# A change to a kernel

A Trainium2 kernel in raw Bass. Each change is traced through the code before it is run; then its result is given, and at the end why.

## The inputs

From the reference program:

~~~python
D_MODEL = 1024
BATCH = 1
SEQ = 512
DEPTH = 1
SG_WIDTH = 512
SG_GROUPS = 8
SG_GROUP_DIM = SG_WIDTH // SG_GROUPS
CHUNK = 128
CV_WIDTH = 512
CV_KERNEL = 31
SB_HEADS = 8
SB_HEAD_DIM = 64
SB_WIDTH = SB_HEADS * SB_HEAD_DIM
Q_BLOCK = 128
N_BRANCH = 3
D_FF = 2816
FFN_KERNEL = 3
IN_COLS = 2 * SG_WIDTH + 2 * CV_WIDTH + 3 * SB_WIDTH + N_BRANCH * D_MODEL
EPS = 1e-6
D_RNN = 1024
N_RNN_BLOCKS = 8
RNN_BLOCK = D_RNN // N_RNN_BLOCKS
CONV_WIDTH = 4
LRU_C = 8.0
HEAD_DIM = 64
N_Q_HEADS = 16
N_KV_HEADS = 4
Q_PER_KV = N_Q_HEADS // N_KV_HEADS
D_ATTN = N_Q_HEADS * HEAD_DIM
D_KV = N_KV_HEADS * HEAD_DIM
WINDOW = 128
BLOCK = 128
ROPE_DIM = HEAD_DIM // 4
ROPE_THETA = 500000.0
NORM_EPS = 1e-6
OFF_RNN_X = 0
OFF_RNN_G = OFF_RNN_X + D_RNN
OFF_Q = OFF_RNN_G + D_RNN
OFF_K = OFF_Q + D_ATTN
OFF_V = OFF_K + D_KV
OFF_ATTN_G = OFF_V + D_KV
OFF_MERGE_R = OFF_ATTN_G + D_ATTN
OFF_MERGE_A = OFF_MERGE_R + D_MODEL
D_IN = OFF_MERGE_A + D_MODEL
_drawn_inputs = setup_inputs
def setup_inputs(seed=0):
    out = dict(first_inputs(seed))
    for name, value in second_inputs(seed + 1).items():
        if name != "x":
            out[name + "_2"] = value
    return out
def setup_inputs(seed=0):
    import zlib
    import numpy as np
    out = dict(_drawn_inputs(seed))
    spreads = {}
    factors = {'sg_ln_g': 4.952,
     'sg_ln_b': 4.713,
     'cv_ln_g': 2.93,
     'cv_ln_b': 3.515,
     'q_norm_g': 7.554,
     'k_norm_g': 7.9,
     'norm_g_2': 8.0,
     'conv_b_2': 5.558,
     'lru_b_a_2': 42.343,
     'lru_b_x_2': 35.286,
     'attn_sinks_2': 38.72,
     'final_norm_g_2': 8.086}
    for name, (base, spread) in spreads.items():
        noise = np.random.default_rng([zlib.crc32(name.encode()), seed]).standard_normal(out[name].shape)
        drawn = base * np.exp(spread * noise) if base else spread * noise
        out[name] = __import__('jax').numpy.asarray(drawn.astype(out[name].dtype))
    for name, factor in factors.items():
        out[name] = (out[name] * factor).astype(out[name].dtype)
    return out
~~~

## The kernel

This version passes the check below. Parts that the changes do not touch are left out, as marked.

~~~python
import math
from contextlib import ExitStack
import concourse.bass as bass
from concourse import mybir
F32 = mybir.dt.float32
F32R = mybir.dt.float32r
ALU = mybir.AluOpType
ACT = mybir.ActivationFunctionType
AX = mybir.AxisListType
P = 128
SEQ = 512
TT = SEQ // P
D = 1024
KD = D // P
W = 512
KW = W // P
CHUNK = 128
CVK = 31
HEADS = 8
DH = 64
D_FF = 2816
NF = D_FF // P
FFK = 3
EPS = 1e-6
BIG = 1e30
RNN_TAPS = 4
# ... lines 27 to 41 left out
U_GA = U_G + 12
U_GR = U_GA + 8
U_H = U_GR + 16
# ... lines 45 to 51 stand in the diff
DR_E = DR_D + KD
DR_F = DR_E + 2 * NF
DR_G = DR_F + KD
# ... lines 55 to 58 left out
V_CVW = 0
V_QKG = V_CVW + CVK * KW
V_FW = [128, 128 + NF * 2, 256]
V_CW2 = V_FW[1] + NF * 2
V_LN1 = V_CW2 + RNN_TAPS * KD
V_FB = V_FW[2] + NF * 2
V_BG = V_FB + NF * 2
V_LN2 = V_BG + 3 * KD
V_NG2 = V_LN2 + KD
V_CVB = 384
V_CLG = V_CVB + KW
V_CLB = V_CLG + KW
V_CB2 = V_CLB + KW
V_BA = V_CB2 + KD
V_BX = V_BA + KD
V_LAM = V_BX + KD
V_END = V_LAM + KD
assert V_LN1 + KD == 256 and V_NG2 + KD == 384
S_RTOK = 0
S_SP8 = 4
S_QKS = 16
S_LN = 80
# ... lines 81 to 87 stand in the diff
    if U_C <= n < U_D:
        return "M" if (n - U_C) % 6 < 4 else "T"
    if U_F <= n < U_G - 4:
# ... lines 91 to 94 left out
def program(nc, x, ln1_g, w_in, b_gate, sg_ln_g, sg_ln_b, sg_w, sg_b, w_a_out, cv_w, cv_b, cv_ln_g,
            cv_ln_b, w_b_out, q_norm_g, k_norm_g, w_c_out, w_out, ln2_g, w_up, ffn_conv_w,
            ffn_conv_b, w_down, norm_g_2, w_in_2, conv_w_2, conv_b_2, lru_w_a_2, lru_b_a_2,
            lru_w_x_2, lru_b_x_2, lru_lambda_2, attn_sinks_2, w_rnn_out_2, w_attn_out_2, w_o_2,
            final_norm_g_2, rope, out):
    base = (nc.sbuf_base + 31) // 32 * 32
    def at(name, shape, dt, kb):
        size = 4 * math.prod(shape[1:])
        assert base + int(kb * 1024) + size <= 229344, name
        return nc.alloc_sbuf_tensor_at(name, shape, dt, offset=base + int(kb * 1024))
    with ExitStack() as ctx:
# ... lines 106 to 108 left out
        XH = at("XH", [P, KD, SEQ], F32R, 48)
        XL = at("XL", [P, KD, SEQ], F32R, 64)
        IDENT = at("IDENT", [P, P], F32, 80)
        NTRI = at("NTRI", [P, P], F32, 80.5)
        NONE_ = at("NONES", [P, P], F32, 81)
        ONES = at("ONES", [P, P], F32, 81.5)
        MSTR = at("MSTR", [P, 2, P], F32, 82)
        MMIN = at("MMIN", [P, 2, P], F32, 83)
        VEC = at("VEC", [P, 512], F32, 84)
        RBC = at("RBC", [P, SEQ], F32, 86)
        SGB = at("SGB", [P, KW, P], F32, 88)
        SMALL = at("SMALL", [P, 256], F32, 90)
        SS = at("SS", [P, SEQ], F32, 91)
        SQ = at("SQ", [P, SEQ], F32, 93)
        MINC = at("MINC", [P, P], F32, 95)
        SINK = at("SINK", [P, 16], F32, 95.5)
        ROPE = at("ROPE", [P, TT, 16], F32, 95.5625)
        XTOK = at("XTOK", [P, TT, D], F32, 96)
# ... lines 127 to 132 stand in the diff
        TG1 = at("TG1", [P, SEQ], F32, 144)
        CPAD = at("CPAD", [P, KW, 544], F32, 146)
        CACC = at("CACC", [P, KW, SEQ], F32, 155)
        UU = at("UU", [P, KW, SEQ], F32, 163)
        ATT = at("ATT", [P, KW, SEQ], F32, 171)
# ... lines 138 to 143 left out
        ROWS = at("ROWS", [P, 4, P], F32, 195)
# ... lines 145 to 188 left out
        PS = ctx.enter_context(nc.psum_tensor("PS", [P, 8, 512], F32))
        XSCR = nc.dram_tensor("x_channel_major", [P, KD * SEQ], F32, kind="Internal").ap()
        def sem(name):
            return ctx.enter_context(nc.semaphore(name))
        landed = [sem("landed0"), sem("landed1")]
        x_in = [sem(f"x_in{t}") for t in range(TT)]
        vec_in, bc_in, sgw_in = sem("vec_in"), sem("bc_in"), sem("sgw_in")
# ... lines 196 to 198 left out
        consts = sem("consts")
        ss_added = sem("ss_added")
        ss_clear = sem("ss_clear")
        hi_done, lo_done = sem("hi_done"), sem("lo_done")
# ... lines 203 to 208 stand in the diff
        stat_done, ms_ready, rt_ready, r_ready = (sem("stat_done"), sem("ms_ready"),
                                                  sem("rt_ready"), sem("r_ready"))
# ... lines 211 to 261 left out
        def col(c, n=1):
            return VEC[:, c:c + n]
# ... lines 264 to 301 left out
                    yield rows(w_o_2, r0, 4, c * 512, 512)
        block = ctx.enter_context(nc.Block())
# ... lines 304 to 313 stand in the diff
                  .then_inc(landed[p % 2], 16)
                if p == 2:
                    sp.dma_start(SGW[:], sg_w[0].rearrange("g t s -> t g s")).then_inc(sgw_in, 16)
                    sp.dma_start(SGLN[:, 0, :], sg_ln_g[0].partition_broadcast(P)).then_inc(bc_in, 16)
                    sp.dma_start(SGLN[:, 1, :], sg_ln_b[0].partition_broadcast(P)).then_inc(bc_in, 16)
                    for g in range(8):
                        sp.dma_start(SGB[g % 2 * DH:(g % 2 + 1) * DH, g // 2, :],
                                      sg_b[0, g].partition_broadcast(DH)).then_inc(bc_in, 16)
# ... lines 322 to 328 stand in the diff
                    sp.wait_ge(sc_done, HEADS)
                    sp.dma_start(X1[:].rearrange("p k s -> p (k s)"), XSCR).then_inc(xres_in, 16)
                if p == U_GR // 2 + 1:
                    sp.wait_ge(q2t_ready, KD + KVH)
                    sp.dma_start(LRUW[:, 0:KD, :], lru_w_a_2[0].rearrange("n c d -> c n d"))\
                      .then_inc(lruw_in, 16)
                    sp.dma_start(LRUW[:, KD:, :], lru_w_x_2[0].rearrange("n c d -> c n d"))\
                      .then_inc(lruw_in, 16)
                if p == U_G // 2 + 4:
                    sp.wait_ge(drained, DR_G)
                    sp.dma_start(XSCR, X1[:].rearrange("p k s -> p (k s)")).then_inc(x1_out, 16)
                if p == U_H // 2 + 12:
                    sp.wait_ge(x1_out, 16)
                    sp.wait_ge(pv_read, 16)
                    sp.dma_start(XRES[:].rearrange("p k s -> p (k s)"), XSCR).then_inc(x1_in, 16)
                if p == U_H // 2 + 2:
                    sp.wait_ge(bd_done, KD)
                    sp.dma_start(FG[:], final_norm_g_2.partition_broadcast(P)).then_inc(fg_in, 16)
            for t in range(TT):
                sp.wait_ge(fin_ready, t + 1)
                sp.dma_start(out.rearrange("o (t p) d -> p (o t) d", p=P)[:, t, :], XT2[:, t, :])\
                  .then_inc(stored, 16)
            sp.wait_ge(stored, 16 * TT)
        @block.gpsimd
        def _(pool):
            n = 0
            def mask(t, fill, in_value, pattern, base, mult, op):
# ... lines 356 to 358 left out
                pool.wait_ge(gchain, n)
                pool.affine_select(out=t, in_=t, compare_op=op, fill=fill, base=base,
# ... lines 361 to 367 stand in the diff
            mask(MSTR[:], 0.0, 1.0, [[0, 2], [1, P]], 0, -1, ALU.is_gt)
            mask(MMIN[:], -BIG, BIG, [[0, 2], [1, P]], 0, -1, ALU.is_gt)
# ... lines 370 to 385 stand in the diff
            squares(2)
            pool.wait_ge(unit_done, U_G)
# ... lines 388 to 391 left out
            pool.affine_select(out=AM[:, 1, :], in_=AM[:, 1, :], compare_op=ALU.is_gt, fill=-BIG,
                               base=0, pattern=[[1, P]], channel_multiplier=-1).then_inc(consts, 1)
            pool.affine_select(out=AM[:, 2, :], in_=AM[:, 2, :], compare_op=ALU.is_ge, fill=-BIG,
                               base=0, pattern=[[-1, P]], channel_multiplier=1).then_inc(consts, 1)
            pool.memset(K2T[:, :, 0:P], 0.0).then_inc(consts, 1)
            pool.memset(UP2[:, :, 0:4], 0.0).then_inc(consts, 1)
# ... lines 398 to 403 left out
            for j in range(33):
# ... lines 405 to 420 left out
                if q == 3 and 0 < m <= KD // 2:
                    for c in (2 * m - 2, 2 * m - 1):
                        pool.wait_ge(yg_ready, m)
                        pool.wait_ge(h_ready, c + 1)
                        pool.tensor_tensor(YR[:, c, :], YR[:, c, :], GT[:, c % 4, :], ALU.mult)\
# ... lines 426 to 458 stand in the diff
                ins.then_inc(schain, 1)
                ns += 1
                act.wait_ge(schain, ns)
            def hi(n, i=0):
                act.wait_ge(landed[n // 2 % 2], 16 * (n // 4 + 1) + 16 * i)
                if n >= 4:
                    act.wait_ge(unit_done, n - 3 + 4 * i)
                act.activation(ring(WH, n), staged(n), ACT.Copy).then_inc(hi_done, 1)
            def feed(e, k, src, g, dr):
# ... lines 468 to 492 stand in the diff
                    if 4 * j + t > 0:
                        act.wait_ge(qk_red, 4 * j + t)
                    act.activation(TG1[:], QK[:, j, t, :], ACT.Square).then_inc(qk_sq, 1)
                if n == U_B - 4:
                    act.wait_ge(qk_ms, 1)
                    act.activation(SMALL[:, S_QKS:S_QKS + 64], SMALL[:, S_QKS:S_QKS + 64], ACT.Sqrt)\
                       .then_inc(qk_rt, 1)
                if j == 2:
                    act.wait_ge(drained, DR_A + 8 + t + 1)
# ... lines 502 to 504 left out
            act.activation(SMALL[:, S_LN + 40:S_LN + 44], SMALL[:, S_LN + 40:S_LN + 44], ACT.Sqrt)\
               .then_inc(vg_sd, 1)
            for i in range(12):
                hi(U_B + i + 4)
                if i in (0, 1):
                    if i == 0:
                        act.wait_ge(xscr_out, 16)
                        act.wait_ge(vec_ready, 3)
                    for c in range(KW):
                        act.wait_ge(qkt_t, 4 * i + c + 1)
                        act.activation(QKT[:, i, c, :], PS[:, 2 + c, :], ACT.Copy,
                                       scale=col(V_QKG + i)).then_inc(qkt_ready, 1)
# ... lines 517 to 539 left out
            for b in range(3):
                if b == 0:
                    act.wait_ge(tg_used, 8)
                    act.wait_ge(av_done, HEADS)
                    src = UU
                elif b == 1:
                    act.wait_ge(att_read, HEADS)
                    src = ATT
                for q in range(2):
                    for r in range(6):
# ... lines 550 to 553 left out
                        if b < 2 and q == 0 and r == 0:
                            if b:
                                act.wait_ge(unit_done, n)
                            act.activation(BH[:], src[:], ACT.Copy).then_inc(bh_ready, 1)
                        if b == 1 and q == 1 and r == 3:
                            for c in range(KW):
# ... lines 560 to 562 left out
                                act.activation(TG1[:], CACC[:, c, :], ACT.Square).then_inc(c_sq, 1)
# ... lines 564 to 659 left out
            def window_exp(w):
                buf, c0 = S2[w % 2], S_ATT + 20 * (w % 2)
                act.wait_ge(s2_max, w + 1)
                for par in range(2):
                    for idx in range(2):
                        j = 2 * par + idx
                        act.activation(buf[:, par, idx, :], buf[:, par, idx, :], ACT.Exp,
                                       bias=SMALL[:, c0 + 4 + j:c0 + 5 + j],
                                       accum_out=SMALL[:, c0 + 12 + j:c0 + 13 + j])\
# ... lines 669 to 718 left out
            def merge_high(m):
                act.wait_ge(merged2, m + 1)
                act.activation(M2H[:, m, :], MERG2[:, m, :], ACT.Copy).then_inc(m2h_ready, 1)
            act.wait_ge(consts, 13)
# ... lines 723 to 765 left out
            for t in range(TT):
                act.wait_ge(x2t_t, t + 1)
                act.activation(XT2[:, t, :], PS[:, 4 + 2 * (t % 2):6 + 2 * (t % 2), :]
                               .rearrange("p b c -> p (b c)"), ACT.Copy).then_inc(x2t_ready, 1)
            for i in range(4):
                hi(U_O + i + 4)
            for c in range(2):
                for t in range(TT):
# ... lines 774 to 777 left out
                    act.activation(SQF[:, 0:512], XT2[:, t, c * 512:c * 512 + 512], ACT.Square,
                                   accum_out=SMALL[:, z:z + 1]).then_inc(fin_sq, 1)
                    if c:
                        act.wait_ge(fin_ms, t + 1)
                        act.activation(SMALL[:, S_FIN + t:S_FIN + t + 1],
                                       SMALL[:, S_FIN + t:S_FIN + t + 1], ACT.Sqrt).then_inc(fin_sd, 1)
        @block.vector
        def _(dve):
            nv = 0
            def link(ins):
                nonlocal nv
                ins.then_inc(vchain, 1)
                nv += 1
                dve.wait_ge(vchain, nv)
            def lo(n, i=0):
                dve.wait_ge(hi_done, n + 1 + 4 * i)
# ... lines 794 to 838 stand in the diff
                    dst = (QK[:, 0, t, :], QK[:, 1, t, :], VSG[:, t, :], VATT[:, t, :])[j]
                    dve.tensor_scalar(dst, PS[:, 4 * (j % 2) + t, :], rtok(t), None, ALU.mult)\
                       .then_inc(drained, 1)
                if 0 <= j < 2:
                    dve.wait_ge(qk_sq, 4 * j + t + 1)
                    dve.tensor_reduce(SMALL[:, S_QKS + 8 * (4 * j + t):S_QKS + 8 * (4 * j + t) + 8],
                                      TG1[:].rearrange("p (h d) -> p h d", d=DH), AX.X, ALU.add)\
                       .then_inc(qk_red, 1)
                if n == U_B - 5:
                    dve.wait_ge(qk_red, 8)
                    dve.tensor_scalar(ssq, ssq, 1.0 / DH, EPS, ALU.mult, ALU.add).then_inc(qk_ms, 1)
# ... lines 850 to 859 left out
                if n == U_B:
# ... lines 861 to 867 left out
                    for tt in range(TT):
                        dve.bn_aggr(SMALL[:, S_LN + 24 + 2 * tt:S_LN + 26 + 2 * tt],
                                    SMALL[:, S_LN + 6 * tt:S_LN + 6 * tt + 6]).then_inc(vchain, 1)
# ... lines 871 to 887 left out
            def taps(k):
                nonlocal taps_done
                for _ in range(k):
# ... lines 891 to 899 left out
                    else:
                        dve.wait_ge(c_tap, taps_done - 1)
                        ins = dve.scalar_tensor_tensor(
# ... lines 903 to 979 left out
            for b in range(3):
                for q in range(2):
                    for r in range(6):
# ... lines 983 to 992 left out
                        if r == 5:
                            for m in range(4):
                                mm = 4 * q + m
                                dve.wait_ge(gs_ready, 8 * b + 4 * q + m + 1)
                                dst = MERG[:, mm, :] if b == 0 else TMPY[:]
                                if b == 2 and mm:
                                    dve.wait_ge(merged, mm)
                                dve.tensor_tensor(dst, PS[:, 4 + m, :], GS[:, m, :], ALU.mult)\
                                   .then_inc(drained, 1)
                                if b:
                                    dve.wait_ge(drained, DR_C + 16 * b + 8 * q + 4 + m + 1)
                                    ins = dve.tensor_tensor(MERG[:, mm, :], MERG[:, mm, :], TMPY[:],
# ... lines 1005 to 1009 left out
                        if b < 2 and q == 0 and r == 0:
                            src = (UU, ATT)[b]
# ... lines 1012 to 1015 left out
                        if b == 1 and q == 1 and r == 1:
# ... lines 1017 to 1020 left out
                            dve.tensor_tensor(TG1[:], TG1[:], TG0[:], ALU.add).then_inc(c_sum, 1)
# ... lines 1022 to 1027 left out
                        if b == 1 and q == 1 and r == 3:
                            for c in range(KW):
                                dve.wait_ge(c_sq, c + 1)
                                if c:
                                    dve.wait_ge(c_ssum, c)
                                    ins = dve.tensor_tensor(TG0[:], TG0[:], TG1[:], ALU.add)
# ... lines 1034 to 1051 left out
            for m in range(4):
# ... lines 1053 to 1060 left out
                dve.tensor_tensor(MERG[:, 4 + m, :], MERG[:, 4 + m, :], TMPY[:], ALU.add)\
# ... lines 1062 to 1065 left out
            lo(U_D + 2)
            lo(U_D + 3)
            dve.wait_ge(xres_in, 16)
            for m in range(KD):
                dve.wait_ge(unit_done, U_D + m + 1)
                dve.tensor_tensor(X1[:, m, :], PS[:, m % 4, :], X1[:, m, :], ALU.add)\
                   .then_inc(drained, 1)
                dve.wait_ge(drained, DR_D + m + 1)
# ... lines 1074 to 1080 stand in the diff
                dve.wait_ge(y_first, 4 * f0 + r + 1 + 4 * i)
                dve.scalar_tensor_tensor(YB[:, r, :], UPB[:, r, 3:515], VEC[:, bass.ds(V_FW[1] + c, 1)],
                                         YB[:, r, :], ALU.mult, ALU.add).then_inc(y_tap, 1)
                dve.wait_ge(y_tap, 4 * f0 + r + 1 + 4 * i)
                dve.scalar_tensor_tensor(YB[:, r, :], UPB[:, r, 2:514], VEC[:, bass.ds(V_FW[0] + c, 1)],
                                         YB[:, r, :], ALU.mult, ALU.add).then_inc(y_conv, 1)
            def up_body(i, f0, last):
                for r in range(4):
                    dve.wait_ge(unit_done, U_E + 4 * f0 + r + 1 + 4 * i)
                    dve.tensor_tensor(UPB[:, r, 4:516], PS[:, r, :], RBC[:], ALU.mult)\
# ... lines 1091 to 1108 left out
            def ff_lo(kk, i=0):
                dve.wait_ge(fh_ready, kk + 1 + 2 * i)
                dve.tensor_tensor(FL[:, kk % 2], GF[:, bass.ds(2 * kk + 4 * i, 2), :],
                                  FH[:, kk % 2].bitcast(F32), ALU.subtract).then_inc(fl_ready, 1)
# ... lines 1113 to 1125 left out
            for m in range(KD):
# ... lines 1127 to 1130 left out
                dve.tensor_tensor(X1[:, m, :], PS[:, (m + 4) % 8, :], X1[:, m, :], ALU.add)\
                   .then_inc(drained, 1)
                if m in (3, 4):
                    lo(U_G + m - 3)
                dve.wait_ge(drained, DR_F + m + 1)
                feed(2, m, X1, V_NG2)
            lo(U_G + 2)
            lo(U_G + 3)
            for j in range(3):
                for t in range(TT):
                    if j == 0:
# ... lines 1142 to 1148 stand in the diff
                    if j < 2:
                        dve.tensor_scalar(Q2[:, t, 512 * j:512 * j + 512], PS[:, 4 - 4 * j + t, :], rtok(t),
                                          DH ** -0.5, ALU.mult, ALU.mult).then_inc(drained, 1)
                    else:
                        dve.tensor_scalar(KDUP[:, t, :, 0:DH],
                                          PS[:, 4 + t, 0:256].rearrange("p (g d) -> p g d", d=DH),
# ... lines 1155 to 1157 left out
                    if j == 0:
                        lo(U_G + t + 8)
                    if j == 1:
                        lo(U_G + t + 12)
            dve.wait_ge(drained, DR_G + 12)
            for v, nh in ((Q2[:].rearrange("p t (h d) -> p t h d", d=DH), 16),
# ... lines 1164 to 1175 left out
                dve.tensor_tensor(a, r_[0], r_[1], ALU.subtract).then_inc(rope_ready, 1)
                dve.tensor_tensor(b2, r_[2], r_[3], ALU.add).then_inc(rope_ready, 1)
            dve.wait_ge(rope_ready, 4)
            dve.tensor_copy(KDUP[:, :, :, DH:], KDUP[:, :, :, 0:DH]).then_inc(rope_ready, 1)
            for m in range(KD):
                dve.wait_ge(unit_done, U_GA + m + 1)
                dve.tensor_tensor(YA[:, m, :], PS[:, m % 2, :], RBC[:], ALU.mult).then_inc(drained, 1)
# ... lines 1183 to 1191 left out
            def window_max(w):
# ... lines 1193 to 1198 left out
                for par in range(2):
                    dve.tensor_tensor(buf[:, par].rearrange("p i (b c) -> p i b c", b=2),
                                      PS[:, 6 + par, :].rearrange("p (i b c) -> p i b c", i=2, b=2),
                                      mask.unsqueeze(1).broadcast_to([P, 2, 2, P]),
                                      ALU.add).then_inc(s2_mask, 1)
# ... lines 1204 to 1211 left out
            def window_rcp(w):
                dve.wait_ge(s2_exp, 5 * w + 5)
                link(dve.tensor_tensor(att(w, 16), att(w, 12), att(w, 8), ALU.add))
                dve.reciprocal(att(w, 16), att(w, 16)).then_inc(s2_rcp, 1)
            def rec_conv(c):
                dve.wait_ge(uc_first, c + 1)
                for j in (2, 1, 0):
                    ins = dve.scalar_tensor_tensor(
# ... lines 1220 to 1250 left out
            def drain(j):
# ... lines 1252 to 1267 left out
                else:
                    mm = 4 * (h // 8 % 2) + h % 4
# ... lines 1270 to 1320 left out
            for t in range(TT):
                dve.wait_ge(x2t_ready, t + 1)
                v = XT2[:, t, 0:512]
                dve.tensor_tensor(v, PS[:, t, :], v, ALU.add).then_inc(drained, 1)
            dve.wait_ge(fg_in, 16)
            for t in range(TT):
                dve.wait_ge(out_done, t + 1)
                v = XT2[:, t, 512:1024]
                dve.tensor_tensor(v, PS[:, 4 + t, :], v, ALU.add).then_inc(drained, 1)
# ... lines 1330 to 1332 left out
                dve.tensor_scalar(s_, s_, 1.0 / D, EPS, ALU.mult, ALU.add).then_inc(fin_ms, 1)
# ... lines 1334 to 1338 left out
        def _(pe):
            def mm(out_, lhsT, rhs, start, stop):
                return pe.matmul(out_, lhsT, rhs, start=start, stop=stop, skip_group_check=True)
# ... lines 1342 to 1367 left out
            def tm_unit(n, u, bank0, xh, xl, ready=None, free=None):
                unit(n)
                wh, wl = ring(WH, n), ring(WL, n)
                for t in range(TT):
                    if u == 0 and free:
                        free(t)
                    for k in range(2):
                        kk = 2 * u + k
                        if ready and t == 0:
                            ready(kk)
                        ts = slice(t * P, (t + 1) * P)
                        last = split_mm(PS[:, bank0 + t, :], xh[:, kk, ts], xl[:, kk, ts],
                                        wh[:, k, :], wl[:, k, :], kk == 0, kk == KD - 1)
# ... lines 1381 to 1391 stand in the diff
                    last = mm(PS[:, b, t:t + 1], SS[:, t * P:(t + 1) * P], ONES[:, 0:1], True, True)
                last.then_inc(stat_done, 1)
# ... lines 1394 to 1421 stand in the diff
                return PS[:, b0 + c0 // 512, c0 % 512:c0 % 512 + n]
            for i in range(12):
                pe.wait_ge(drained, DR_B + i - 1 if i >= 2 else DR_A + 8 + i + 1)
                cm_unit(U_B + i, i % 2, XH, XL)
                if i == 0:
                    pe.wait_ge(drained, DR_B)
                if i < 2:
                    pe.wait_ge(qk_ready, 4 * i + 4)
                    for c in range(KW):
                        if i:
                            pe.wait_ge(qkt_ready, c + 1)
                        for t in range(TT):
                            last = tr(PS[:, 2 + c, t * P:(t + 1) * P], QK[:, i, t, c * P:(c + 1) * P])
# ... lines 1435 to 1460 left out
                if 0 <= h < HEADS:
                    if h == 0:
                        pe.wait_ge(qkt_ready, 8)
                        pe.wait_ge(consts, 8)
# ... lines 1465 to 1485 left out
            def branch(b, i, ln):
                n0 = U_C + 12 * b
                for q in range(2):
                    for r in range(4):
# ... lines 1490 to 1494 left out
                        if ln == 1 and q == 1 and r == 2:
                            pe.wait_ge(c_sum, 1)
                            pe.wait_ge(drained, DR_C + 24)
                            mm(PS[:, 4, :], ONES[:], TG1[:], True, True).then_inc(c_mean, 1)
                        if ln == 1 and q == 1 and r == 3:
                            pe.wait_ge(c_cent, KW)
                        if ln == 2 and q == 0 and r == 0:
                            pe.wait_ge(c_ssum, KW)
                            pe.wait_ge(drained, DR_C + 32)
                            mm(PS[:, 5, :], ONES[:], TG0[:], True, True).then_inc(c_var, 1)
# ... lines 1505 to 1537 left out
            def up_body(f0, i, first):
                for r in range(4):
                    pe.wait_ge(drained, DR_E + 4 * f0 - 4 + r + 1 + 4 * i)
                    cm_unit(U_E + 4 * f0 + r, r, XH, XL, 4 * i, x_parts(1) if first and r == 0 else None)
                    if first and r == 0:
                        stats(1)
# ... lines 1544 to 1546 left out
            def down_body(kk, i, start, stop):
                pe.wait_ge(fh_ready, kk + 1 + i)
                pe.wait_ge(fl_ready, kk + 1 + i)
# ... lines 1550 to 1556 stand in the diff
                    wh, wl = ring(WH, n), ring(WL, n)
                    for m in range(4):
                        for k in range(2):
# ... lines 1560 to 1583 left out
                        last.then_inc(down_done, 1)
            for j in range(3):
# ... lines 1586 to 1592 stand in the diff
                        pe.wait_ge(drained, DR_G)
                        stats(2)
            for i in range(KD + 1):
                if i < KD:
                    pe.wait_ge(drained, DR_GA - 1 + i if i >= 2 else DR_G + 8)
                    cm_unit(U_GA + i, i % 2, XH, XL)
# ... lines 1599 to 1614 left out
            def block_diagonal(c):
# ... lines 1616 to 1621 left out
                mm(PS[:, 3, :], LRUW[:, KD + c, :], UC[c % 2][:], True, True).then_inc(bd_done, 1)
            def window_scores(w):
                g, nb = divmod(w, TT)
                if w == 0:
                    pe.wait_ge(q2t_ready, KD + KVH)
                    pe.wait_ge(consts, 13)
# ... lines 1628 to 1705 left out
            for t in range(TT):
                for u in range(4):
# ... lines 1708 to 1710 left out
                    for k in range(2):
                        kk, ts = 2 * u + k, slice(t * P, (t + 1) * P)
# ... lines 1713 to 1740 left out
~~~

## The check

Each version is built for the chip and then run in the instruction-level simulator with its race detector on. The run must end, and the outputs must be finite and agree with the reference within bounds. A version can fail by a data race, a semaphore race, a deadlock, NaN or inf, wrong values, a read of memory that it has not written, or a refusal by the build. The simulator fills memory that was never written with NaN and refuses most reads of bytes that still belong to an earlier tile.

## Change 1, to the kernel above

~~~diff
--- before.py
+++ after.py
@@ -45,7 +45,7 @@
 U_O = U_H + 32
 U_END = U_O + 8
 BRANCHES = (0, 2, 1)
-DR_A = KD
+DR_A = 0
 DR_B = DR_A + 16
 DR_C = DR_B + 12
 DR_D = DR_C + 48
@@ -81,7 +81,7 @@
 S_ATT = 140
 S_FIN = 200
 S_NSP8 = 220
-N_VEC = 21
+N_VEC = 20
 def unit_kind(n):
     if n < U_B or U_G <= n < U_GA or n >= U_O:
         return "T"
@@ -127,6 +127,10 @@
         QK = at("QK", [P, 2, TT, W], F32, 96)
         MERG = at("MERG", [P, KD, SEQ], F32, 96)
         XCM = at("XCM", [P, KD, SEQ], F32, 112)
+        XG = at("XG", [P, KD, SEQ], F32, 155)
+        SQX = at("SQX", [P, D], F32, 175)
+        LNR = at("LNR", [P, P], F32, 179)
+        LNG = at("LNG", [P, KD], F32, 179.5)
         QKT = at("QKT", [P, 2, KW, SEQ], F32, 112)
         VATT = at("VATT", [P, TT, W], F32, 128)
         VSG = at("VSG", [P, TT, W], F32, 136)
@@ -203,6 +207,12 @@
         unit_done = sem("unit_done")
         drained = sem("drained")
         xt_done = sem("xt_done")
+        ln_clear, ln_in, ln_t, lng_ready = sem("ln_clear"), sem("ln_in"), sem("ln_t"), sem("lng_ready")
+        xcm_done, xg_done, xh_tok, xl_tok = (sem("xcm_done"), sem("xg_done"), sem("xh_tok"),
+                                             sem("xl_tok"))
+        sq_tok, ms_tok, rt_tok, rt_diag, rb_done = (sem("sq_tok"), sem("ms_tok"), sem("rt_tok"),
+                                                    sem("rt_diag"), sem("rb_done"))
+        rb_ready = sem("rb_ready")
         vec_t, vec_ready = sem("vec_t"), sem("vec_ready")
         wt_t, wt_ready = sem("wt_t"), sem("wt_ready")
         xh_ready, xl_ready, sq_ready = sem("xh_ready"), sem("xl_ready"), sem("sq_ready")
@@ -304,10 +314,40 @@
         @block.sync
         def _(sp):
             xt = x.rearrange("o (t p) d -> p (o t) d", p=P)
-            for t in range(TT):
+            def vec_rows(c, src):
+                n, r = src.shape[0], c
+                assert r // P == (r + n - 1) // P
+                sp.dma_start(ROWS[r % P:r % P + n, r // P, :], src).then_inc(vec_in, 16)
+            def r128(v):
+                return v.rearrange("(n p) -> n p", p=P)
+            def dma_vectors():
+                for j in range(2):
+                    vec_rows(V_FW[j], r128(ffn_conv_w[0, j]))
+                vec_rows(V_CW2, conv_w_2[0].rearrange("j (n p) -> (j n) p", p=P))
+                vec_rows(V_CVW, cv_w[0].rearrange("j (n p) -> (j n) p", p=P))
+                for i, g in enumerate((q_norm_g, k_norm_g)):
+                    for h in range(2):
+                        sp.dma_start(ROWS[V_QKG + i:V_QKG + i + 1, 0, h * DH:(h + 1) * DH], g)\
+                          .then_inc(vec_in, 16)
+                vec_rows(V_FW[2], r128(ffn_conv_w[0, 2]))
+                vec_rows(V_FB, r128(ffn_conv_b[0]))
+                vec_rows(V_BG, b_gate[0].rearrange("j (n p) -> (j n) p", p=P))
+                vec_rows(V_LN2, r128(ln2_g[0]))
+                vec_rows(V_NG2, r128(norm_g_2[0]))
+                for c, v in ((V_CVB, cv_b), (V_CLG, cv_ln_g), (V_CLB, cv_ln_b), (V_CB2, conv_b_2),
+                             (V_BA, lru_b_a_2), (V_BX, lru_b_x_2), (V_LAM, lru_lambda_2)):
+                    vec_rows(c, r128(v[0]))
+                return 20
+            for t in range(2):
                 sp.dma_start(XTOK[:, t, :], xt[:, t, :]).then_inc(x_in[t], 16)
             for p, src in enumerate(transfers()):
                 kd, ncol = src.shape[1], src.shape[2]
+                if p == 1:
+                    for t in range(2, TT):
+                        sp.dma_start(XTOK[:, t, :], xt[:, t, :]).then_inc(x_in[t], 16)
+                if p == 2:
+                    sp.wait_ge(vec_ready, 1)
+                    assert dma_vectors() == N_VEC
                 if p >= 2:
                     sp.wait_ge(lo_done, 2 * p - 2)
                 sp.dma_start(STAGE[:, p % 2, :].rearrange("p (k c) -> p k c", k=kd, c=ncol), src)\
@@ -322,7 +362,7 @@
                     sp.dma_start(SINK[:], attn_sinks_2[0].partition_broadcast(P)).then_inc(bc_in, 16)
                     sp.dma_start(ROPE[:], rope.rearrange("(t p) c -> p t c", p=P)).then_inc(bc_in, 16)
                 if p == 3:
-                    sp.wait_ge(drained, KD)
+                    sp.wait_ge(xcm_done, TT)
                     sp.dma_start(XSCR, XCM[:].rearrange("p k s -> p (k s)")).then_inc(xscr_out, 16)
                 if p == U_C // 2 + 6:
                     sp.wait_ge(xscr_out, 16)
@@ -361,7 +401,6 @@
                                    pattern=pattern, channel_multiplier=mult).then_inc(consts, 1)
             mask(IDENT[:], 0.0, 1.0, [[-1, P]], 0, 1, ALU.is_equal)
             pool.memset(ONES[:], 1.0).then_inc(consts, 1)
-            pool.memset(SS[:], 0.0).then_inc(ss_clear, 1)
             mask(MINC[:], 0.0, 1.0, [[1, P]], 0, -1, ALU.is_ge)
             mask(NTRI[:], 0.0, -1.0, [[-1, P]], 0, 1, ALU.is_ge)
             pool.memset(NONE_[:], -1.0).then_inc(consts, 1)
@@ -370,16 +409,17 @@
             pool.memset(CPAD[:, :, 0:32], 0.0).then_inc(consts, 1)
             def squares(e):
                 for k in range(KD):
-                    pool.wait_ge(sq_ready, KD * e + k + 1)
+                    pool.wait_ge(sq_ready, KD * (e - 1) + k + 1)
                     if k == 0:
-                        pool.wait_ge(ss_clear, e + 1)
+                        pool.wait_ge(ss_clear, e)
                     else:
-                        pool.wait_ge(ss_added, KD * e + k)
+                        pool.wait_ge(ss_added, KD * (e - 1) + k)
                     pool.tensor_tensor(SS[:], SS[:], SQ[:], ALU.add).then_inc(ss_added, 1)
                 if e < 2:
-                    pool.wait_ge(stat_done, e + 1)
+                    pool.wait_ge(stat_done, e)
                     pool.memset(SS[:], 0.0).then_inc(ss_clear, 1)
-            squares(0)
+            pool.wait_ge(rb_done, 1)
+            pool.memset(SS[:], 0.0).then_inc(ss_clear, 1)
             squares(1)
             pool.wait_ge(merged, KD)
             pool.memset(UPB[:, :, 0:4], 0.0).then_inc(consts, 1)
@@ -426,33 +466,8 @@
                             .then_inc(yr_ready, 1)
         @block.scalar
         def _(act):
-            def vec_rows(c, src):
-                n, r = src.shape[0], c
-                assert r // P == (r + n - 1) // P
-                act.dma_start(ROWS[r % P:r % P + n, r // P, :], src).then_inc(vec_in, 16)
-            def r128(v):
-                return v.rearrange("(n p) -> n p", p=P)
-            def dma_vectors():
-                vec_rows(V_LN1, r128(ln1_g[0]))
-                for j in range(2):
-                    vec_rows(V_FW[j], r128(ffn_conv_w[0, j]))
-                vec_rows(V_CW2, conv_w_2[0].rearrange("j (n p) -> (j n) p", p=P))
-                vec_rows(V_CVW, cv_w[0].rearrange("j (n p) -> (j n) p", p=P))
-                for i, g in enumerate((q_norm_g, k_norm_g)):
-                    for h in range(2):
-                        act.dma_start(ROWS[V_QKG + i:V_QKG + i + 1, 0, h * DH:(h + 1) * DH], g)\
-                           .then_inc(vec_in, 16)
-                vec_rows(V_FW[2], r128(ffn_conv_w[0, 2]))
-                vec_rows(V_FB, r128(ffn_conv_b[0]))
-                vec_rows(V_BG, b_gate[0].rearrange("j (n p) -> (j n) p", p=P))
-                vec_rows(V_LN2, r128(ln2_g[0]))
-                vec_rows(V_NG2, r128(norm_g_2[0]))
-                for c, v in ((V_CVB, cv_b), (V_CLG, cv_ln_g), (V_CLB, cv_ln_b), (V_CB2, conv_b_2),
-                             (V_BA, lru_b_a_2), (V_BX, lru_b_x_2), (V_LAM, lru_lambda_2)):
-                    vec_rows(c, r128(v[0]))
-                return 21
-            act.wait_ge(vec_ready, 1)
-            assert dma_vectors() == N_VEC
+            act.wait_ge(ln_clear, 1)
+            act.dma_start(LNR[0:KD, :], ln1_g[0].rearrange("(n p) -> n p", p=P)).then_inc(ln_in, 16)
             ns = 0
             def link(ins):
                 nonlocal ns
@@ -468,25 +483,44 @@
                 act.wait_ge(drained, dr)
                 act.activation(XH[:, k, :], src[:, k, :], ACT.Copy, scale=col(g + k))\
                    .then_inc(xh_ready, 1)
-                if KD * e + k > 0:
-                    act.wait_ge(ss_added, KD * e + k)
+                if KD * (e - 1) + k > 0:
+                    act.wait_ge(ss_added, KD * (e - 1) + k)
                 act.activation(SQ[:], src[:, k, :], ACT.Square).then_inc(sq_ready, 1)
             def roots(e):
-                act.wait_ge(ms_ready, 2 * e + 1)
+                act.wait_ge(ms_ready, 2 * e - 1)
                 act.activation(RBC[:], RBC[:], ACT.Sqrt).then_inc(rt_ready, 1)
-                act.wait_ge(ms_ready, 2 * e + 2)
+                act.wait_ge(ms_ready, 2 * e)
                 act.activation(SMALL[:, 0:TT], SMALL[:, 0:TT], ACT.Sqrt).then_inc(rt_ready, 1)
+            def x_copy(t):
+                act.wait_ge(xt_done, t + 1)
+                act.activation(XCM[:, :, t * P:(t + 1) * P],
+                               PS[:, 2 * t:2 * t + 2, :].rearrange("p b (k s) -> p (b k) s", s=P),
+                               ACT.Copy).then_inc(xcm_done, 1)
+            def x_high(t):
+                act.wait_ge(xg_done, t + 1)
+                act.activation(XH[:, :, t * P:(t + 1) * P], XG[:, :, t * P:(t + 1) * P], ACT.Copy)\
+                   .then_inc(xh_tok, 1)
+            x_copy(0)
+            x_high(0)
             hi(0)
+            x_high(1)
+            x_copy(1)
             hi(1)
-            act.wait_ge(vec_ready, 2)
-            for k in range(KD):
-                feed(0, k, XCM, V_LN1, k + 1)
-                if k in (1, 3):
-                    hi(2 + k // 2)
+            x_high(2)
+            x_high(3)
+            x_copy(2)
+            x_copy(3)
+            hi(2)
+            hi(3)
+            for t in range(TT):
+                if t:
+                    act.wait_ge(sq_tok, t)
+                act.activation(SQX[:], XTOK[:, t, :], ACT.Square, accum_out=SMALL[:, t:t + 1])\
+                   .then_inc(sq_tok, 1)
+            act.wait_ge(ms_tok, 1)
+            act.activation(SMALL[:, 0:TT], SMALL[:, 0:TT], ACT.Sqrt).then_inc(rt_tok, 1)
             for n in range(U_A, U_B):
                 hi(n + 4)
-                if n == 2:
-                    roots(0)
                 j, t = divmod(n - 4, 4)
                 if j in (0, 1):
                     act.wait_ge(drained, DR_A + 4 * j + t + 1)
@@ -794,45 +828,73 @@
                 dve.tensor_tensor(ring(WL, n), staged(n), ring(WH, n).bitcast(F32), ALU.subtract)\
                    .then_inc(lo_done, 1)
             def feed(e, k, src, g):
-                dve.wait_ge(xh_ready, KD * e + k + 1)
+                dve.wait_ge(xh_ready, KD * (e - 1) + k + 1)
                 dve.scalar_tensor_tensor(XL[:, k, :], src[:, k, :], col(g + k),
                                          XH[:, k, :].bitcast(F32), ALU.mult, ALU.subtract)\
                    .then_inc(xl_ready, 1)
             def norm(e):
-                dve.wait_ge(stat_done, e + 1)
+                dve.wait_ge(stat_done, e)
                 b = 2 if e == 2 else 6
                 dve.tensor_scalar(RBC[:], PS[:, b + 1, :], 1.0 / D, EPS, ALU.mult, ALU.add)\
                    .then_inc(ms_ready, 1)
                 dve.tensor_scalar(SMALL[:, 0:TT], PS[:, b, 0:TT], 1.0 / D, EPS, ALU.mult, ALU.add)\
                    .then_inc(ms_ready, 1)
-                dve.wait_ge(rt_ready, 2 * e + 2)
+                dve.wait_ge(rt_ready, 2 * e)
                 dve.reciprocal(SMALL[:, 0:TT], SMALL[:, 0:TT]).then_inc(r_ready, 1)
                 dve.reciprocal(RBC[:], RBC[:]).then_inc(r_ready, 1)
             def rtok(t):
                 return SMALL[:, t:t + 1]
+            def x_gain(t):
+                dve.wait_ge(xt_done, t + 1)
+                dve.tensor_tensor(XG[:, :, t * P:(t + 1) * P],
+                                  PS[:, 2 * t:2 * t + 2, :].rearrange("p b (k s) -> p (b k) s", s=P),
+                                  LNG[:].unsqueeze(2).broadcast_to([P, KD, P]), ALU.mult)\
+                   .then_inc(xg_done, 1)
+            def x_low(t):
+                ts = slice(t * P, (t + 1) * P)
+                dve.wait_ge(xh_tok, t + 1)
+                dve.tensor_tensor(XL[:, :, ts], XG[:, :, ts], XH[:, :, ts].bitcast(F32), ALU.subtract)\
+                   .then_inc(xl_tok, 1)
+            dve.memset(LNR[:], 0.0).then_inc(ln_clear, 1)
             dve.memset(ROWS[:], 0.0).then_inc(vec_ready, 1)
-            for k in range(KD):
-                dve.wait_ge(xt_done, k + 1)
-                dve.tensor_copy(XCM[:, k, :], PS[:, k, :]).then_inc(drained, 1)
-            dve.wait_ge(drained, KD)
-            dve.wait_ge(vec_t, 1)
-            dve.tensor_copy(VEC[:], PS[:, 0, :]).then_inc(vec_ready, 1)
-            dve.wait_ge(vec_ready, 2)
-            dve.tensor_scalar(col(V_QKG), col(V_QKG), DH ** -0.5, None, ALU.mult)\
-               .then_inc(vec_ready, 1)
-            for k in range(KD):
-                feed(0, k, XCM, V_LN1)
-                if k in (1, 3):
-                    lo(k - 1)
-                    lo(k)
+            dve.wait_ge(ln_t, 1)
+            dve.tensor_copy(LNG[:], PS[:, 7, 0:KD]).then_inc(lng_ready, 1)
+            dve.wait_ge(lng_ready, 1)
+            x_gain(0)
+            x_gain(1)
+            x_low(0)
+            lo(0)
+            x_low(1)
+            x_gain(2)
+            x_gain(3)
+            x_low(2)
+            lo(1)
+            x_low(3)
+            lo(2)
+            lo(3)
+            tok = SMALL[:, 0:TT]
+            dve.wait_ge(sq_tok, TT)
+            dve.tensor_scalar(tok, tok, 1.0 / D, EPS, ALU.mult, ALU.add).then_inc(ms_tok, 1)
+            dve.wait_ge(rt_tok, 1)
+            link(dve.reciprocal(tok, tok))
+            dve.wait_ge(consts, 1)
+            dve.tensor_tensor(SS[:].rearrange("p (t s) -> p t s", s=P),
+                              IDENT[:].unsqueeze(1).broadcast_to([P, TT, P]),
+                              tok.unsqueeze(2).broadcast_to([P, TT, P]), ALU.mult).then_inc(rt_diag, 1)
             ssq = SMALL[:, S_QKS:S_QKS + 64]
             for n in range(U_A, U_B + 4):
                 j, t = divmod(n - 4, 4)
                 if n < U_B:
                     lo(n + 4)
                 if n == 2:
-                    norm(0)
-                    dve.wait_ge(r_ready, 2)
+                    dve.wait_ge(vec_t, 1)
+                    dve.tensor_copy(VEC[:], PS[:, 6, :]).then_inc(vec_ready, 1)
+                    dve.wait_ge(vec_ready, 2)
+                    dve.tensor_scalar(col(V_QKG), col(V_QKG), DH ** -0.5, None, ALU.mult)\
+                       .then_inc(vec_ready, 1)
+                if n == 6:
+                    dve.wait_ge(rb_done, 1)
+                    dve.tensor_copy(RBC[:], PS[:, 0, :]).then_inc(rb_ready, 1)
                 if n >= 4:
                     if t == 0:
                         dve.wait_ge(unit_done, U_A + 4 * j + 4)
@@ -1074,7 +1136,7 @@
                 feed(1, m, X1, V_LN2)
                 lo(U_D + m + 4)
             norm(1)
-            dve.wait_ge(r_ready, 4)
+            dve.wait_ge(r_ready, 2)
             dve.wait_ge(consts, 9)
             def up_conv(r, f0, i):
                 c = r % 2 + (NF if r >= 2 else 0) + 2 * f0 + 2 * i
@@ -1142,7 +1204,7 @@
                         lo(U_G + t + 4)
                     if j == 0 and t == 2:
                         norm(2)
-                        dve.wait_ge(r_ready, 6)
+                        dve.wait_ge(r_ready, 4)
                 for t in range(TT):
                     if t == 0:
                         dve.wait_ge(unit_done, U_G + 4 * j + 4)
@@ -1381,11 +1443,11 @@
                 last.then_inc(unit_done, 1)
             def x_parts(e):
                 def ready(k):
-                    pe.wait_ge(xh_ready, KD * e + k + 1)
-                    pe.wait_ge(xl_ready, KD * e + k + 1)
+                    pe.wait_ge(xh_ready, KD * (e - 1) + k + 1)
+                    pe.wait_ge(xl_ready, KD * (e - 1) + k + 1)
                 return ready
             def stats(e):
-                pe.wait_ge(ss_added, KD * (e + 1))
+                pe.wait_ge(ss_added, KD * e)
                 b = 2 if e == 2 else 6
                 mm(PS[:, b + 1, :], ONES[:], SS[:], True, True)
                 for t in range(TT):
@@ -1394,28 +1456,42 @@
             def tr(out_, in_):
                 return pe.transpose(out_, in_, IDENT[:])
             pe.wait_ge(consts, 2)
+            pe.wait_ge(ln_in, 16)
+            tr(PS[:, 7, 0:P], LNR[:]).then_inc(ln_t, 1)
             for t in range(TT):
                 pe.wait_ge(x_in[t], 16)
+                if t == TT - 1:
+                    pe.wait_ge(lng_ready, 1)
                 for k in range(KD):
-                    last = tr(PS[:, k, t * P:(t + 1) * P], XTOK[:, t, k * P:(k + 1) * P])
-                    if t == TT - 1:
-                        last.then_inc(xt_done, 1)
-            pe.wait_ge(vec_in, 16 * N_VEC)
-            pe.wait_ge(drained, 1)
-            for r in range(4):
-                last = tr(PS[:, 0, r * P:(r + 1) * P], ROWS[:, r, :])
-            last.then_inc(vec_t, 1)
-            pe.wait_ge(vec_ready, 2)
+                    last = tr(PS[:, 2 * t + k // 4, k % 4 * P:(k % 4 + 1) * P],
+                              XTOK[:, t, k * P:(k + 1) * P])
+                last.then_inc(xt_done, 1)
+            def first_tile(t):
+                pe.wait_ge(xcm_done, t // 2 + 1)
+                pe.wait_ge(xg_done, t // 2 + 1)
+                pe.wait_ge(xh_tok, t + 1)
+                pe.wait_ge(xl_tok, t + 1)
             for j in range(4):
+                if j == 1:
+                    pe.wait_ge(xcm_done, TT)
+                    pe.wait_ge(vec_ready, 2)
+                if j == 2:
+                    pe.wait_ge(rb_ready, 1)
                 for u in range(4):
                     n = U_A + 4 * j + u
-                    tm_unit(n, u, 4 * (j % 2), XH, XL, x_parts(0) if j == 0 else None,
-                            lambda t: pe.wait_ge(drained, 4 * j + t + 1))
+                    tm_unit(n, u, 4 * (j % 2), XH, XL, None,
+                            (first_tile if j == 0 else None if j == 1 else
+                             lambda t: pe.wait_ge(drained, DR_A + 4 * j - 8 + t + 1)))
                     if n == 2:
-                        pe.wait_ge(drained, KD)
-                        stats(0)
-                    if n == 3:
-                        pe.wait_ge(ms_ready, 2)
+                        pe.wait_ge(vec_in, 16 * N_VEC)
+                        pe.wait_ge(xcm_done, TT)
+                        for r in range(4):
+                            last = tr(PS[:, 6, r * P:(r + 1) * P], ROWS[:, r, :])
+                        last.then_inc(vec_t, 1)
+                    if n == 6:
+                        pe.wait_ge(drained, DR_A + 1)
+                        pe.wait_ge(rt_diag, 1)
+                        mm(PS[:, 0, :], ONES[:], SS[:], True, True).then_inc(rb_done, 1)
             packed = [(0, 0, 512), (512, 1, 384), (1024, 2, 256), (896, 3, 128)]
             def head_z(h, c0, n):
                 b0 = 2 + 3 * (h % 2)
@@ -1550,7 +1626,7 @@
                 for half in range(2):
                     n = U_F + 2 * kk + half
                     if start and half == 0:
-                        pe.wait_ge(ms_ready, 4)
+                        pe.wait_ge(ms_ready, 2)
                     elif start:
                         pe.wait_ge(drained, DR_F)
                     unit(n, 2 * i)
@@ -1586,7 +1662,7 @@
                 for u in range(4):
                     n = U_G + 4 * j + u
                     if j == 1 and u == 0:
-                        pe.wait_ge(ms_ready, 6)
+                        pe.wait_ge(ms_ready, 4)
                     tm_unit(n, u, 4 - 4 * (j % 2), XH, XL, x_parts(2) if j == 0 else None,
                             lambda t: pe.wait_ge(drained, (DR_F, DR_F + 4, DR_G)[j] + t + 1))
                     if j == 0 and u == 2:
~~~

### Trace

1. Hunks in order.
   - `DR_A` goes from 8 to 0, shifting every DR_ constant; `N_VEC` goes from 21 to 20.
   - New buffers: XG 155–171 KiB, SQX 175–179, LNR 179–179.5, LNG at 179.5. New semaphores are added for them.
   - SP takes over the vector rows (without V_LN1); x tiles 2 and 3 move to p == 1; the XSCR store waits on `xcm_done`.
   - Pool drops the first SS memset and `squares(0)`; the memset moves behind `rb_done`.
   - ACT loads LNR and gains `x_copy`, `x_high` and token squares.
   - DVE gains `x_gain`, `x_low`, the diagonal in SS, and RBC from bank 0.
   - PE uses banks 2t and 2t+1 per token tile, bank 7 for LNR, bank 6 for ROWS, and bank 0 for the RBC product.
   - Epoch counts drop by one in `norm`, `roots`, `stats`, `feed` and `x_parts`.

2. Drained count. The eight XCM drains are gone, so the first increment is now j = 0, t = 0, which makes `drained` 1. ACT waits `DR_A + 4*j + t + 1`, which is 1 for that tile. For PE, j = 2 gives 0+8−8+t+1 = t+1, and j = 3 gives 4+t+1. The bare `drained, KD` waits that are printed (SP at p == 3, PE before `stats(0)`, DVE after the XCM copies) are replaced or dropped. Printed later waits use DR_ names, so they shift together.

3. Vector rows. The calls make 2+1+1+4+1+1+1+1+1+7 = 20, equal to `N_VEC`, so the assert holds. SP waits `vec_ready` 1 (the ROWS memset) before them, and PE waits 320 on `vec_in`. Nothing printed still reads the V_LN1 columns; the ROWS rows there hold zeros from the memset, not unwritten bytes.

4. Start-up order. DVE clears LNR, ACT waits `ln_clear` and issues the DMA, PE waits `ln_in` 16 and transposes into bank 7, and DVE copies 8 columns to LNG and waits `lng_ready` on itself. PE's t = 3 writes banks 6 and 7 only after `lng_ready` 1. Could x_in[2] or x_in[3] starve PE? SP issues them at p == 1, before any wait of its own, so no cycle forms.

5. Shapes. For tile t, PE writes chunk k at bank 2t+k//4, column 128·(k%4). The view `p b (k s) -> p (b k) s` is 8 chunks of 128, matching XCM's k and LNG's broadcast. `x_gain` has only one PSUM input, so it is legal on VectorE. XH and XL are written as F32R from XG, the same split as before.

6. PSUM reuse in j = 0. Unit 0 writes banks 0–3. `first_tile(0)` needs xcm_done 1, xg_done 1, xh_tok 1 and xl_tok 1: tile 0's banks 0 and 1 have been read. t = 2 needs both counts at 2, releasing banks 2 and 3. t = 3 needs xl_tok 4, which follows xh_tok 4 and xg_done 4. At n = 2 PE rewrites bank 6 after `xcm_done` 4, so both readers of tile 3 are finished. j = 1 starts on banks 4–7 after xcm_done 4 and vec_ready 2, so the VEC copy out of bank 6 is done too.

7. Do ACT and DVE read one bank at once? `x_copy(0)` and `x_gain(0)` both wait only `xt_done` 1 and both read banks 0 and 1. `x_copy(1)` follows `x_high(1)`, which waits xg_done 2; `x_copy(2)` and `x_copy(3)` likewise follow `x_high(3)`. So only tile 0 has the overlap. The Trainium skill's PSUM page says that ScalarE-read with VectorE-read on one bank and quadrant raises a collision on silicon. It is two reads, with no value disturbed in a memory model that orders writes against reads; whether this detector counts read pairs is not settled by the printed code. This stays open as the main risk.

8. Interleaving of ACT and DVE. ACT runs copy0, high0, hi0, high1, copy1, hi1, high2, high3, copy2, copy3, hi2, hi3. DVE runs gain0, gain1, low0, lo0, low1, gain2, gain3, low2, lo1, low3, lo2, lo3. low0 needs high0, which needs gain0; lo0 needs hi0; low1 needs high1, which needs gain1; lo1 needs hi1, which comes before high2; low3 needs high3, which needs gain3. SP's p = 2 needs lo_done 2, met at lo1. Every wait points backwards.

9. Statistics. ACT squares XTOK[:, t] into SQX with the sum in SMALL[:, t], chained by `sq_tok`. DVE waits 4, scales, ACT takes the root after `ms_tok`, and DVE takes the reciprocal through `link`, which self-waits. Then SS[k, t·128+s] = IDENT[k,s]·tok[k,t], after consts 1 (IDENT). ONES against SS sums over partitions, so bank 0 column t·128+s holds token s of tile t on all partitions: the right RBC.

10. Bank 0 at n = 6. PE finishes unit 6, then waits drained 1 and rt_diag 1. On DVE, n = 4 drains t = 0 before n = 6. At n = 6 DVE first does `lo(10)`, needing hi(10), which needs unit_done 7; unit 6 gives that before PE's product. Then rb_done, the copy, and rb_ready. PE's j = 2 waits rb_ready before bank 0. DVE later reads RBC after unit_done from U_B, which PE could raise only past rb_ready, so the read after write is ordered.

11. Unit 2 cycle test. DVE at n = 2 does lo(6), needing hi(6) and unit_done 3, then vec_t. PE gives unit_done 3, then transposes ROWS without needing lo(6), and unit 3 needs weights from lo(3). No loop here.

12. SS on Pool. The memset waits rb_done 1 and raises ss_clear to 1; `squares(1)` waits 1, adds to 8; `stats(1)` waits 8 and raises stat_done to 1; the second memset makes ss_clear 2 for `squares(2)`. `norm(1)` raises ms_ready to 1 and 2, `roots(1)` waits 1 and 2, rt_ready reaches 2, r_ready 2. Epoch 2 gives 4 throughout, matching PE's `ms_ready, 4` and DVE's `r_ready, 4`.

13. Overlays. XTOK under QK: DVE waited sq_tok 4 before writing QK. XCM under QKT: ACT waits `xscr_out` 16, and that store waits xcm_done 4. XG under CACC and UU and SQX under ATT are finished before DVE's main loop. What lies at 179–180 KiB is left out; LNR is last read at ln_t, and LNG by x_gain(3), both before SP's lo_done 2.

14. Weighing. Waits, counts, shapes and overlays close. The riskiest new access is `x_copy(0)` beside `x_gain(0)`, two reads of banks 0 and 1 that no wait orders. For later writes, `first_tile` closes those banks with its xcm_done and xg_done waits. If the detector flags read pairs on one bank, the failure would be B; the likelier course is a pass.

Verdict before the run: it passes the check (chance of passing: 66 in 100).

### Result

The version failed with a data race.

~~~text
PsumBankConflict: PSUM bank conflict (core 0): Activation READ(PS) and the earlier DVE READ(PS) both use PSUM bank 0, partitions 0-31, and nothing orders them: the earlier instruction is DVE instruction #4 and engine Activation is only synchronized with DVE instructions through #1.
Prior Instruction I-2106 : DVE TensorTensor wait:S[xt_done]>=1 out=[dt.float32@XG_73_set:[[4096, 128], [512, 8], [1, 128]]] in=[dt.float32@PS_set:[[4096, 128], [1, 1024]], dt.float32@LNG_76_set:[[8, 128], [1, 8], [0, 128]]] op=AluOpType.mult  update:S[xg_done]++1
Current Instruction I-614 : ACT Activation wait:S[xt_done]>=1 out=[dt.float32@XCM_72_set:[[4096, 128], [512, 8], [1, 128]]] in=[dt.float32@PS_set:[[4096, 128], [1, 1024]], 0, 1, 0] func=ActivationFunctionType.Copy  update:S[xcm_done]++1
~~~

## Trying a fix

Step 7 found this overlap and left it open: I-614 is `x_copy(0)`, I-2106 is `x_gain(0)`, and the conflict is named on bank 0. Activation knows DVE only through #1, while the gain is #4. `x_high(0)` already waits `xg_done` 1, so it must precede the copy.

~~~diff
--- before.py
+++ after.py
@@ -501,6 +501,6 @@
                 act.activation(XH[:, :, t * P:(t + 1) * P], XG[:, :, t * P:(t + 1) * P], ACT.Copy)\
                    .then_inc(xh_tok, 1)
+            x_high(0)
             x_copy(0)
-            x_high(0)
             hi(0)
             x_high(1)
~~~

`x_high(0)` waits `xg_done` 1, so Activation reads banks 0 and 1 only after DVE has finished with them; the other copies already have such an order. The gain needs nothing from Activation but the LNR load, which Activation issues before both, so the swap forms no cycle, and no count changes. The copy may overlap `x_gain(1)`, which reads banks 2 and 3. What remains is a second fault hidden by the early stop, likeliest in the left-out tenants at 179 KiB. Chance of passing: 80 in 100.

The patched version failed with a data race.

~~~text
RaceCondition: Single-core race (core 0)
READ(MINC_66) without proper synchronization with prior op WRITE(MINC_66) which is Pool instruction #10, but this READ is only synchronized with Pool instructions through #8.
Prior Instruction I-425 :  PL TensorScalarAffineSelect wait:S[gchain]>=2 out=[dt.float32@MINC_66_set:[[128, 128], [1, 128]]] in=[R[Pool_zero], dt.float32@MINC_66_set:[[128, 128], [1, 128]]] base=0 pattern=[[1, 128]] channel_multiplier=-1 compare_op=AluOpType.is_ge fill_value=nan  update:S[consts]++1
Current Instruction I-2265 : DVE TensorTensor wait:S[wt_t]>=1 out=[dt.float32@WT_87_set:[[1024, 128], [1, 512]]] in=[dt.float32@PS_set+3072:[[4096, 128], [1, 512]], dt.float32@MINC_66_set:[[128, 128], [0, 4], [1, 128]]] op=AluOpType.mult  update:S[wt_ready]++1
~~~

### A second try, on top of the first

The bank conflict is gone, so the first try's cause held; a race that the early stop hid now shows. I-2265 on DVE reads MINC, which Pool's I-425, #10, writes, while DVE is ordered only through Pool's #8. The printed Pool code raises `consts` for IDENT, ONES, MINC, NTRI, NONES, MSTR, MMIN and CPAD, 1 to 8. DVE's new wait asks for 1, and PE's start waits 2, which likely accounts for #8. Formerly `norm(0)` waited `stat_done`, which followed `squares(0)`, issued after all these constants. Change 1 removed that chain, losing the order for MINC. MSTR, MMIN and CPAD lose it too, wherever no later wait restores it. Raising DVE's existing wait to 8 restores it for all of them before the main loop.

~~~diff
--- before.py
+++ after.py
@@ -878,5 +878,5 @@
             dve.wait_ge(rt_tok, 1)
             link(dve.reciprocal(tok, tok))
-            dve.wait_ge(consts, 1)
+            dve.wait_ge(consts, 8)
             dve.tensor_tensor(SS[:].rearrange("p (t s) -> p t s", s=P),
                               IDENT[:].unsqueeze(1).broadcast_to([P, TT, P]),
~~~

With `consts` at 8, DVE follows the MINC select and every other start-up constant, and engines that later wait on DVE inherit this. Pool reaches 8 before its first wait on another engine, `rb_done` 1, so no cycle forms. The ninth increment follows `merged`, which DVE work after this wait feeds, so it is ordered. A further order that only `stats(0)` supplied, or an overlay in left-out lines, remains the risk. Chance of passing: 82 in 100.

The patched version passed the check.

The run confirms both repairs together, though not on a chip. They cure the two faults: the swap orders the bank reads, and the wait orders Pool's constants before DVE's later reads. The swap gives up the overlap of `x_copy(0)` with `x_gain(0)`. MINC alone needs `consts` 3; at 8 the SS diagonal also waits for five later constants. A wait before the MINC read would serve too. That MSTR, MMIN and CPAD needed mending was not tested; the account of #8 rests partly on left-out lines.

## Why change 1 failed

The first fault is decided by the rule of the Trainium skill's PSUM page: two engines on one bank and quadrant at once collide, reads against reads included. Before the change DVE alone read these transposes, and ACT read XCM from SBUF after `drained`.

The second is decided by another rule: a wait on a counting semaphore orders only the work behind the increments it counts. A count of 1 covers IDENT and nothing that Pool writes later. What protected MINC before were chains meant for the statistics. One ran from Pool's additions through PE to DVE's `norm(0)`. Another, which the second try does not name, ran through ACT: its old `feed` waited on `ss_added` between one `xh_ready` increment and the next, and DVE's old `feed` waited on `xh_ready`. Change 1 removed both from the start-up.

A chip is at risk from the first: the page measured `PSUM_COLLISION` on 20/20 overlapping executes, mostly with wrong data in colliding readers. One semaphore releases both readers here, so overlap is likely; this kernel on a chip is not run.

The trace in hindsight. Step 7 found the exact pair, banks and missing wait, then discounted it: "It is two reads, with no value disturbed in a memory model that orders writes against reads". That was assumed. The check refuses exactly such a pair, and the PSUM page that the step cited says that colliding readers mostly get wrong data, so on a chip "no value disturbed" would not hold either. The page's rule and the printed order were enough to forecast the conflict. Step 7's account of tiles 1 to 3 holds.

The second fault was not traced. Step 1 lists the removal of `squares(0)`, and step 9 accepts `consts` 1 because IDENT is ready, which is right for the SS write. No step asks what else DVE had learned of Pool through `stat_done`. Step 12 follows the new SS counts and does not compare them with the old chain. Step 14 then says that the waits close and calls a pass "the likelier course". The patched version needed both orders.

To carry over. When a change gives one PSUM bank and quadrant a second reader on another engine, look for a wait that puts one read after the other's completion; a semaphore that releases both readers orders neither against the other, and two reads collide as well. When a change removes a chain of waits, list every buffer whose order rested on it, not only the buffers that the chain served by name.
